# A change to a kernel

A Trainium2 kernel in raw Bass. Each change is traced through the code before it is run; then its result is given, and at the end why.

## The inputs

From the reference program:

~~~python
D_MODEL = 1024
BATCH = 1
SEQ = 256
DEPTH = 2
N_MIXERS = 2
HEAD_DIM = 64
N_HEADS = D_MODEL // HEAD_DIM
N_KV = 4
GQA = N_HEADS // N_KV
ROT_DIM = HEAD_DIM // 4
ROPE_THETA = 500000.0
NORM_EPS = 1e-6
Q_W = N_HEADS * HEAD_DIM
KV_W = N_KV * HEAD_DIM
CMP_LEN = 32
CMP_STRIDE = 16
CMP_HID = 4 * HEAD_DIM
SEL_BLOCK = 64
SEL_COUNT = 8
WINDOW = 256
NSA_Q_BLOCK = 32
NSA_IN = 2 * Q_W + 6 * KV_W + 3 * N_HEADS
MOBA_BLOCK = 256
MOBA_TOPK = 3
MOBA_Q_BLOCK = 8
MOBA_IN = 2 * Q_W + 2 * KV_W
N_A = (DEPTH + 1) // 2
N_B = DEPTH // 2
DEPTH_2 = 1
FFN_HIDDEN = 2816
FFN_RESIDUAL_WEIGHT = 0.5
MLA_HEADS = 8
MLA_NOPE_DIM = 64
MLA_ROPE_DIM = 32
MLA_V_DIM = 64
Q_LORA_RANK = 192
KV_LORA_RANK = 128
ROPE_THETA_2 = 10000.0
MAX_POS_OFFSET = 1024
FOX_HEADS = 8
FOX_HEAD_DIM = 64
FOX_WIDTH = FOX_HEADS * FOX_HEAD_DIM
FOX_BF_MIN = 1.0
FOX_BF_MAX = 6.0
MLA_WIDTH = MLA_HEADS * MLA_V_DIM
Q_BLOCK = 128
RMS_EPS = 1e-6
IN_WIDTH = sum(IN_SPLIT_SIZES)
_drawn_inputs = setup_inputs
def setup_inputs(seed=0):
    out = dict(first_inputs(seed))
    for name, value in second_inputs(seed + 1).items():
        if name != "x":
            out[name + "_2"] = value
    return out
def setup_inputs(seed=0):
    import zlib
    import numpy as np
    out = dict(_drawn_inputs(seed))
    spreads = {}
    factors = {'norm_g': 8.0,
     'ada_b': 5.153,
     'nsa_q_norm': 8.0,
     'nsa_k_norm': 8.0,
     'nsa_cmp_pe': 7.2,
     'nsa_cmp_b1': 8.0,
     'nsa_gate_b': 8.0,
     'moba_q_norm': 8.0,
     'moba_k_norm': 8.0,
     'ffn1_norm_2': 6.582,
     'mix_norm_2': 8.0,
     'mla_q_lat_norm_2': 8.0,
     'mla_kv_lat_norm_2': 22.754,
     'mla_q_nope_gain_2': 22.884,
     'mla_q_rope_gain_2': 27.446,
     'mla_k_nope_gain_2': 21.895,
     'mla_k_rope_gain_2': 32.736,
     'fox_q_gain_2': 8.0,
     'fox_k_gain_2': 8.0,
     'b_gate_2': 64.0,
     'ffn2_norm_2': 25.868}
    for name, (base, spread) in spreads.items():
        noise = np.random.default_rng([zlib.crc32(name.encode()), seed]).standard_normal(out[name].shape)
        drawn = base * np.exp(spread * noise) if base else spread * noise
        out[name] = __import__('jax').numpy.asarray(drawn.astype(out[name].dtype))
    for name, factor in factors.items():
        out[name] = (out[name] * factor).astype(out[name].dtype)
    return out
~~~

## The kernel

This version passes the check below. Parts that the changes do not touch are left out, as marked.

~~~python
import numpy as np
import concourse.bass as bass
from concourse import mybir
from concourse.alu_op_type import AluOpType as ALU
from contextlib import ExitStack
F32, F32R, I32 = mybir.dt.float32, mybir.dt.float32r, mybir.dt.int32
ACT = mybir.ActivationFunctionType
AX = mybir.AxisListType
P = 128
D = 1024
S = 256
TT = S // P
KT = D // P
HD = 64
# ... lines 15 to 44 left out
def unit_list():
    ada = lambda i, n0, n1: units_of([(f"ada{i}_{n}", KT, 512, False) for n in range(n0, n1)])
    ffn = lambda i: units_of([(f"ffn{i}_up{n}", KT, 512, True) for n in range(FT // 2)]
                             + [(f"ffn{i}_down{n}", FT, 512, True) for n in range(2)])
    one = lambda name, k=KT, n=512, split=True: units_of([(name, k, n, split)])
    two = lambda name, k=KT: one(f"{name}0", k) + one(f"{name}1", k)
    z, out, out2 = two("moba_z"), two("nsa_out"), two("moba_out")
    a, b = ada(0, 4, 6) + ada(1, 0, 4), ada(1, 4, 6)
# ... lines 53 to 59 stand in the diff
             + [kcvc[0]] + early[0:2] + [kcvc[1]] + early[2:4] + [kskw[0]] + early[4:6] + [kskw[1]] + early[6:8]
             + kcvc[2:] + kskw[2:] + heads
             + one("nsa_vsvw") + nsa
             + two("moba_q") + one("moba_kv") + z[:Z_FIRST] + moba
             + ffn(1)
             + one("mix_lat", KT, LAT) + one("fox_q") + one("fox_k") + one("fox_v")
             + one("mla_qn", 2) + one("mla_qr", 2, 256) + one("mla_kn", 1) + one("mla_v", 1)
             + two("gate_mla") + two("gate_fox") + two("br_fox", KT // 2) + two("br_mla", KT // 2) + two("mix_out")
             + ffn(2))
    units, at = [], 0
# ... lines 70 to 74 left out
    at, out = 0, {}
# ... lines 76 to 117 left out
    def at(self, key=0):
        return self.sem, self.values[key] if self.counted else 0
    def now(self):
        return self.sem, self.n
class Lane:
    def __init__(self, eng):
        self.eng, self.met = eng, {}
    def wait_ge(self, sem, value):
        if self.met.get(sem.name, 0) < value:
            self.eng.wait_ge(sem, value)
            self.met[sem.name] = value
class Rehearsal:
    def then_inc(self, sem, by):
        return self
    def wait_ge(self, sem, value):
        return self
# ... lines 134 to 138 left out
def program(nc, wts, cols_d, rows_d, const_d, pos_d, gate_bias_d, x_d, out_d):
    units, _ = unit_list()
    of, size = {}, {}
    for u, (name, _, _, n, _, kt, _) in enumerate(units):
# ... lines 143 to 147 left out
    with ctx:
# ... lines 149 to 151 left out
        def signal(name, by=1):
            signals.append(Signal(ctx.enter_context(nc.semaphore(name)), by))
            return signals[-1]
# ... lines 155 to 158 left out
        ada = sb("ada", [P, 2, 3 * KT])
        h_hi, h_lo = (sb(n, [P, KT, S], F32R) for n in ("h_hi", "h_lo"))
        scr = sb("scr", [P, TT, D])
# ... lines 162 to 165 left out
        tmp = [sb(f"tmp{i}", [P, 512]) for i in range(2)]
        banks = [ctx.enter_context(nc.psum_tensor(f"bank{i}", [P, 512], F32)) for i in range(8)]
# ... lines 168 to 219 left out
        o_hi, o_lo = (qs[:, :, :].rearrange("p (k i) s -> p i k s", i=2)[:, i, :, :] for i in range(2))
# ... lines 221 to 256 left out
        rounded, rested, streamed = (signal(n) for n in ("w_rounded", "w_rested", "w_streamed"))
        dve_step, act_step, pool_step = (signal(n) for n in ("dve_step", "act_step", "pool_step"))
        masks_done = signal("masks_done")
        filled, zeroed, cond_done, turns_reduced, cos_reduced, sin_done, cos_done, tables_done = (
            signal(n) for n in ("filled", "zeroed", "cond_done", "turns_reduced", "cos_reduced", "sin_done",
                                "cos_done", "tables_done"))
        ada_direct = signal("ada_direct")
        ada_scaled, ada_summed, ada_mac, ada_turned, ada_cols, ada_done, gate_row_done = (
# ... lines 265 to 272 stand in the diff
                                "heads_turned", "heads_placed", "mix_placed"))
        parity_even, parity_odd, tokens_paired, flat_done, cmp_used, gelu_done, cmp_down, kc_squared, kc_normed = (
            signal(n) for n in ("parity_even", "parity_odd", "tokens_paired", "flat_done", "cmp_used", "gelu_done",
                                "cmp_down", "kc_squared", "kc_normed"))
        kc_power, kc_doubled, kc_turned, kc_placed, vc_done, c_scored, c_masked, c_shifted, c_exped = (
            signal(n) for n in ("kc_power", "kc_doubled", "kc_turned", "kc_placed", "vc_done", "c_scored", "c_masked",
                                "c_shifted", "c_exped"))
        c_turned, pc_done, kc_rounded = signal("c_turned"), signal("pc_done"), signal("kc_rounded")
        gate_biased, gate_tanh, gates_turned, gates_done, z_tanh, z_done, v_done = (
            signal(n) for n in ("gate_biased", "gate_tanh", "gates_turned", "gates_done", "z_tanh", "z_done",
                                "v_done"))
        m_scored, m_reduced, shift_done, shift_first = (
            signal(n) for n in ("m_scored", "m_reduced", "shift_done", "shift_first"))
        scored, masked, shifted, exped, divided, p_turned, p_copied, valued = (
            signal(n) for n in ("scored", "masked", "shifted", "exped", "divided", "p_turned", "p_copied", "valued"))
        o_gated, o_rounded, o_rested, o_evicted, o_summed, o_turned, heads_rounded = (
            signal(n) for n in ("o_gated", "o_rounded", "o_rested", "o_evicted", "o_summed", "o_turned",
                                "heads_rounded"))
        y_gated, x_added, silu_done, act_done, a_rounded, a_rested = (
# ... lines 292 to 361 left out
        def head_items(w, scale, v0, kt0):
            return [dict(q=lambda t, h=h: q2_t[0:w, h, t * P:(t + 1) * P], k=lambda n, h=h: k2_t[0:w, h, 0:n],
                         v=lambda j, h=h: tokv2[:, j, v0 + h // 2 * P:v0 + (h // 2 + 1) * P], scale=scale,
                         out=o_acc[:, (h % 2) * S:(h % 2 + 1) * S],
                         close=kt0 + h // 2 if h % 2 else None, st=[stat(TT) for _ in range(4)])
                    for h in range(8)]
        mix_items = head_items(FK, 1.0, 512, 4) + head_items(MQ, MQ ** -0.5, 0, 0)
        parts = ((0, QL), (QL, KVL), (QL + KVL, MR))
        lat_ms, lat_rs = stat(TT * 3), stat(TT * 3)
        lat_v = (tmp[0], tmp[1], tmp[0])
        lat_cols = ((0, P, col("q_lat")[:, 0:1]), (P, QL - P, col("q_lat")[:, 1:2]), (QL, KVL, col("kv_lat")))
        def turned_tile(t, kp):
            return banks[((6, 7), (4, 5))[t][kp // 2]], kp % 2 * S
        direct = {0: (), 1: (3,), 2: (0,), 3: ()}
        last_row = {0: KT - 1, 1: KT - 3, 2: KT - 1, 3: KT - 1}
        def turned_x(i, kp):
            return banks[4 + (kp if i == 0 else kp % 3)]
        def tensor(e):
            w = Lane(e)
            def linear(name, pair, lhs, ready, tokens_out, free, k0=0, late=lambda k: [], between=None):
                hi, lo = lhs
                kts, n = size[name]
                pb, k = pairs[pair], 0
                for j, u in enumerate(of[name]):
                    m, wh, wl = units[u][2], w_hi[place[u] % NSPLIT], w_lo[place[u] % NSPLIT]
                    w.wait_ge(*rounded.at(u))
                    w.wait_ge(*rested.at(u))
                    for kk in range(m):
                        for at in ready(k0 + k + kk):
                            w.wait_ge(*at)
                    if j == 0:
                        for at in free:
                            w.wait_ge(*at)
                    for t in range(TT if tokens_out else 0):
                        for kk, q, p in [(a, 0, b) for a in range(m) for b in range(2)] + [(a, 1, 0) for a in range(m)]:
                            xs = (hi, lo)[q][:, k0 + k + kk, t * P:(t + 1) * P]
                            for at in late(k + kk) if q else ():
                                w.wait_ge(*at)
                            mm = e.matmul(pb[t][:, 0:n], xs, (wh, wl)[p][:, kk * n:(kk + 1) * n],
                                          start=(k + kk == 0 and q == 0 and p == 0),
                                          stop=(k + kk == kts - 1 and q == 1))
                        mm.then_inc(*streamed((u, t)))
                        if between and t == 0:
                            between(j)
                    for kk in range(0 if tokens_out else m):
                        for b in range(n // P):
                            o = pb[b // 2][:, (b % 2) * S:(b % 2) * S + S]
                            xs = [z[:, k0 + k + kk, :] for z in (hi, lo)]
                            ws = [z[:, kk * n + b * P:kk * n + (b + 1) * P] for z in (wh, wl)]
                            for i, (p, q) in enumerate(((0, 0), (0, 1), (1, 0))):
                                mm = e.matmul(o, ws[p], xs[q], start=(k + kk == 0 and i == 0 and b % 2 == 0),
                                              stop=(k + kk == kts - 1 and i == 2 and (b % 2 == 1 or b == n // P - 1)),
                                              skip_group_check=True)
                    if not tokens_out:
                        mm.then_inc(*streamed((u, 1)))
                    k += m
                    yield j
            def whole(steps):
                for _ in steps:
                    pass
            def turn(bank, pieces):
                w.wait_ge(*eye_in.at())
                for o, src in pieces:
                    mm = e.transpose(bank[0:int(np.prod(src.shape[1:])), o:o + src.shape[0]], src, ident)
                return mm
            def ada_columns(c, bank, free):
                acc, n = ada_acc[(c // 2 if c < 4 else c) % 2], c % 6
                w.wait_ge(*eye_in.at())
                w.wait_ge(*(ada_mac.at((c, last_row[c])) if c < 4 else ada_summed.at((c, KT - 1))))
# ... lines 431 to 450 left out
            def norm_turns(i, free, kps=range(KT // 2)):
                for kp in kps:
# ... lines 453 to 456 left out
                    turn(b, [(kk * S + t * P, scr[:, t, (2 * kp + kk) * P:(2 * kp + kk + 1) * P])
                             for kk in range(2) for t in range(TT)]).then_inc(*x_turned((i, kp)))
            def plain_turns(i, kps, stage, free):
                for kp in kps:
# ... lines 461 to 463 left out
                    w.wait_ge(*(free[kp] if kp < 3 else h_rested.at((i, 1))))
                    turn(b, [(kk * S + t * P, x[:, t, (2 * kp + kk) * P:(2 * kp + kk + 1) * P])
                             for kk in range(2) for t in range(TT)]).then_inc(*x_turned((i, kp)))
            def h_of(i):
                return lambda k: [z.at((i, k, 1) if i == 1 else (i, k)) for z in (h_rounded, h_rested)]
            def q_turns(name, p2, bank, free):
                w.wait_ge(*hn_roped.at((name, 1, 0)))
                w.wait_ge(*hn_scaled.at((name, 1, 0)))
                w.wait_ge(*free)
                c0 = int(name[-1]) * 512 + p2 * 2 * P
                turn(bank, [((pp * TT + tt) * P, tokq[:, tt, c0 + pp * P:c0 + (pp + 1) * P])
                            for pp in range(2) for tt in range(TT)]).then_inc(*heads_turned((name, p2)))
            def k_turns(name, br, bank, free):
                w.wait_ge(*hn_roped.at((name, 1, len(hn[name]["parts"]) - 1)))
                w.wait_ge(*hn_scaled.at((name, 1, len(hn[name]["parts"]) - 1)))
                w.wait_ge(*free)
                turn(bank, [((g2 * TT + tt) * P, tokk[:, tt, br * S + g2 * P:br * S + (g2 + 1) * P])
                            for g2 in range(2) for tt in range(TT)]).then_inc(*heads_turned((name, br)))
# ... lines 482 to 519 left out
            def maxima_scores(s, n, free):
# ... lines 521 to 524 left out
                w.wait_ge(*heads_placed.at(("nsa_kskw", 1) if s == "nsa" else ("moba_kv", 0)))
# ... lines 526 to 555 left out
            def pair_attention(s, v_ready, bank_free, hook):
                n, ov = len(slots[s]), values_of(s)
                def values(i, x):
                    it, p = slots[s][i]["items"][x], soft_t[x]
                    w.wait_ge(*exped.at((s, i, x, 1)))
# ... lines 561 to 576 left out
                for i in range(n + 3):
# ... lines 578 to 586 left out
                    if pr is not None:
                        w.wait_ge(*(o_summed.at((s, i - 2)) if s == "nsa" else o_gated.at((s, pr))))
# ... lines 589 to 648 left out
            for i in range(2):
                w.wait_ge(*parity_even.at(1))
                w.wait_ge(*parity_odd.at(1))
                w.wait_ge(*ada_done.at((0, 1)))
                w.wait_ge(*spread.at((0, 1 + i)))
# ... lines 654 to 670 left out
            for k in compress_up(1, banks[2], gelu_done.at((0, 1))):
                if k == 8:
                    w.wait_ge(*kc_doubled.at())
                    w.wait_ge(*kc_normed.at())
                    turn(banks[5], [(0, kc2[:, :, :].rearrange("p a d -> p (a d)"))]).then_inc(*kc_turned())
# ... lines 676 to 694 left out
            for j in linear("nsa_z1", 1, (h_hi, h_lo), h_of(0), False, [m_reduced.at(("nsa", 6))]):
                for n in range(12 + 2 * j, 14 + 2 * j) if j < 3 else ():
                    maxima_scores("nsa", n, filling_free("nsa", n, first))
                if j < 2:
                    compressed_scores(j, (banks[5], banks[6]),
                                      (c_masked.at(0) if j else m_reduced.at(("nsa", 9)),))
                if j == 2:
                    ada_columns(4, banks[0], z_done.at(("nsa_z0", 1)))
                if j == 3:
# ... lines 704 to 710 stand in the diff
                w.wait_ge(*rounded.at(u))
                w.wait_ge(*rested.at(u))
                for at in free:
                    w.wait_ge(*at)
                for kk in range(m):
                    xs = [z[:, k + kk, t * P:(t + 1) * P] for z in (hi, lo)]
                    ws = [z[:, kk * n:(kk + 1) * n] for z in (wh, wl)]
                    for i, (q, p) in enumerate(((0, 0), (0, 1), (1, 0))):
                        if q == 1 or i == 0:
                            w.wait_ge(*ready(k + kk, t)[q])
# ... lines 721 to 726 stand in the diff
                if i == 1:
                    ada_columns(5, banks[0], pc_done.at(1))
                if i in (1, 2, 3):
                    for n in range(16 + 2 * i, 18 + 2 * i):
# ... lines 731 to 744 stand in the diff
            def tile_turns(t, free):
                for kp in range(KT // 2):
                    w.wait_ge(*x_scaled.at((1, kp // 2, t)))
                    w.wait_ge(*free[kp // 2])
# ... lines 749 to 763 stand in the diff
                    if t == 0 and j == 3:
                        tile_turns(1, [y_gated.at(("nsa", 1, 0)), y_gated.at(("nsa", 1, 1))])
                    tile_products("moba_q0", j, t, 1, (h_hi, h_lo), h_tile, y_gated.at(("nsa", 0, 1)))
            whole(linear("moba_q1", 0, (h_hi, h_lo), h_of(1), True, [o_gated.at(("nsa", 3)), ada_cols.at(9)]))
# ... lines 768 to 779 stand in the diff
                            [hn_scaled.at(("moba_kv", 1, 0)), v_done.at(("moba", 1))]):
                for n in range(max(4 * j - 4, 0), 4 * j):
                    maxima_scores("moba", n, filling_free("moba", n, first))
            outs2 = [linear("moba_out0", 1, (o_hi, o_lo), o_two("moba"), True, [z_done.at(("moba_z1", 1))]),
                     linear("moba_out1", 0, (o_hi, o_lo), o_two("moba"), True,
                            [o_rested.at(("moba", 3)), o_evicted.at(("moba", 3))])]
            def moba_hook(i):
# ... lines 787 to 829 left out
            for j in linear("fox_q", 1, (h_hi, h_lo), h_of(3), True, [x_added.at(("ffn1", 1, 1))]):
                if j == 3:
                    w.wait_ge(*const_in.at())
                    w.wait_ge(*f_done.at())
                    w.wait_ge(*h_rested.at((3, 3)))
# ... lines 835 to 838 left out
                    w.wait_ge(*diag_done.at((3, 1)))
                    e.matmul(b[:, S:2 * S], ones, diag[:, :, :].rearrange("p t s -> p (t s)"), start=True,
                             stop=True).then_inc(*f_summed())
            for j in linear("fox_k", 0, (h_hi, h_lo), h_of(3), True, [lat_in.at(1)]):
                if j == 1:
                    for i, (c0, n, _) in enumerate(lat_cols):
# ... lines 845 to 848 left out
                        turn(b, [(tt * P, lat[:, tt, c0:c0 + n]) for tt in range(TT)]).then_inc(*lat_turned(i))
# ... lines 850 to 915 left out
        def scalar(e):
            w = Lane(e)
            ahead = [0]
            def rounds(u, more=3):
                while ahead[0] <= min(u + more, len(units) - 1):
                    v = ahead[0]
                    ahead[0] += 1
                    if v in place:
                        i, c = place[v], units[v][2] * units[v][3]
                        w.wait_ge(*fetched[v % NRAW].at(v))
                        if i >= NSPLIT:
                            w.wait_ge(*streamed.at((split[i - NSPLIT], 1)))
                        e.activation(w_hi[i % NSPLIT][:, 0:c], raw[v % NRAW][:, 0:c],
                                     ACT.Copy).then_inc(*rounded(v))
            def copy(out, src, **more):
                return e.activation(out, src, ACT.Copy, **more)
            def square_half(i, t, j, *after):
                for at in after:
                    w.wait_ge(*at)
                w.wait_ge(*squared.now())
                e.activation(squares[:, t, :], x[:, t, j * 512:(j + 1) * 512], ACT.Square, scale=D ** -0.5,
                             accum_out=halves[i][:, j * TT + t:j * TT + t + 1]).then_inc(*squared((i, t, j)))
            def norm_scales(i, *after):
                w.wait_ge(*norm_power.at(i))
                for at in after:
                    w.wait_ge(*at)
                for j in range(2):
                    for t in range(TT):
                        half = slice(j * 512, (j + 1) * 512)
                        copy(scr[:, t, half], x[:, t, half], scale=norm_rs[i][:, t:t + 1]).then_inc(*x_scaled((i, j, t)))
            def norm_spreads(kps):
                sc, sh = ada[:, 0, KT:2 * KT], ada[:, 0, 0:KT]
                for kp in kps:
                    w.wait_ge(*ada_cols.at(kp // 2))
                    w.wait_ge(*ada_done.at((0, kp // 2)))
                    w.wait_ge(*x_turned.at((0, kp)))
                    for kk in range(2):
                        k = 2 * kp + kk
                        e.activation(h_hi[:, k, :], turned_x(0, kp)[:, kk * S:(kk + 1) * S], ACT.Identity,
                                     bias=sh[:, k:k + 1], scale=sc[:, k:k + 1]).then_inc(*h_rounded((0, k)))
                    if kp > 1:
                        w.wait_ge(*h_rested.at((0, 2 * kp - 3)))
# ... lines 958 to 961 left out
                    act.then_inc(*spread((0, kp)))
            def norm_rounds(i, kps=range(KT // 2), scale=None):
                for kp in kps:
                    k = 2 * kp
                    for kk in range(2):
                        w.wait_ge(*cols_in.at())
                        w.wait_ge(*x_turned.at((i, kp)))
                        copy(h_hi[:, k + kk, :], turned_x(i, kp)[:, kk * S:(kk + 1) * S],
                             scale=scale[:, k + kk:k + kk + 1]).then_inc(*h_rounded((i, k + kk)))
            def head_squares(name, *after):
# ... lines 972 to 975 left out
                for tt in range(TT):
# ... lines 977 to 979 left out
                    e.activation(by_head(squares[:, tt, 0:c], d), by_head(h["pair"][tt][:, 0:c], d), ACT.Square,
                                 scale=rs_head[:, tt:tt + 1] if name.startswith("fox") else
# ... lines 982 to 991 left out
            def copied_squares(name, *after):
# ... lines 993 to 997 left out
                for tt in range(TT):
                    w.wait_ge(*(keys_copied if name == "mla_kn" else hn_copied).at((name, tt)))
                    e.activation(by_head(squares[:, tt, 0:c], d), dst(tt), ACT.Square,
                                 scale=d ** -0.5).then_inc(*hn_squared((name, tt)))
            def q_places(name, gain, p2, bank):
# ... lines 1003 to 1005 left out
                for i, here in enumerate(HALVES):
                    copy(qs[here, h:h + 4, :].rearrange("p (k i) s -> p i k s", i=2)[:, i, :, :],
                         bank[here, :].rearrange("p (k s) -> p k s", k=2),
                         scale=col(gain)[here, :]).then_inc(*heads_rounded((name, p2, i)))
            def k_places(name, gain, br, bank):
                w.wait_ge(*heads_turned.at((name, br)))
                for i, here in enumerate(HALVES):
                    for there in HALVES:
                        copy(kh[there, :, br, :].rearrange("p (k i) s -> p i k s", i=2)[:, i, :, :],
                             bank[here, :].rearrange("p (k s) -> p k s", k=2),
                             scale=col(gain)[here, :]).then_inc(*heads_rounded((name, br, i)))
            def scale_chunk(c, j):
# ... lines 1018 to 1020 left out
                for kk in range(units[u][2]):
# ... lines 1022 to 1025 left out
                    copy(ada_acc[c % 2][:, :] if k == 0 else src, src,
                         scale=cond[:, k:k + 1]).then_inc(*ada_scaled((c, k)))
            def z_half(name, pair, i):
# ... lines 1029 to 1032 left out
                e.activation(v[:, :], pairs[pair][i][:, :], ACT.Tanh, scale=0.5).then_inc(*z_tanh((name, i)))
# ... lines 1034 to 1036 left out
            def first_shifts(s):
                for x_, it in enumerate(slots[s][0]["items"]):
                    w.wait_ge(*m_reduced.at(last_filling(s, it["heads"][1])))
# ... lines 1040 to 1043 left out
            def pair_attention(s, hook):
                n = len(slots[s])
                for i in range(n + 3):
                    for x in range(2 if i < n else 0):
# ... lines 1048 to 1050 left out
                        e.activation(soft_t[x][:, 0:2 * S], banks[4 + x][:, :], ACT.Exp,
                                     scale=HD ** -0.5).then_inc(*exped((s, i, x, 0)))
                        w.wait_ge(*scored.at((s, i, x, 1)))
                        e.activation(soft_t[x][:, 2 * S:3 * S], banks[6][:, x * S:(x + 1) * S], ACT.Exp,
                                     scale=HD ** -0.5).then_inc(*exped((s, i, x, 1)))
                    hook(i, 0)
                    pr = slots[s][i - 2]["close"] if 0 <= i - 2 < n else None
                    if pr is not None:
                        w.wait_ge(*(o_gated if s == "nsa" else o_turned).at((s, pr)))
                        src = gated[:, :, :] if s == "nsa" else banks[0][:, :].rearrange("p (k s) -> p k s", k=2)
                        copy(o_hi[:, 2 * pr:2 * pr + 2, :], src).then_inc(*o_rounded((s, pr)))
                    hook(i, 1)
            def attention(s, items, sm, pt, hook):
                n = len(items)
                for i in range(n + 6):
# ... lines 1066 to 1078 left out
                    if 0 <= i - 1 < n:
                        j = i - 1
                        m, it = sm[j % 4], items[j]
                        _, ng, su, _ = it["st"]
                        w.wait_ge(*shifted.at((s, j)))
                        for t, (c0, c1) in enumerate(((0, P), (P, 3 * P))):
                            e.activation(m[:, c0:c1], m[:, c0:c1], ACT.Exp, bias=ng[:, t:t + 1], scale=it["scale"],
                                         accum_out=su[:, t:t + 1]).then_inc(*exped((s, j, t)))
# ... lines 1087 to 1117 left out
            for tt in range(TT):
                w.wait_ge(*streamed.at((of["nsa_kcvc"][-1], tt)))
                w.wait_ge(*parity_even.at(tt))
                copy(by_parity[:, tt, :, 1, :], by_head(pairs[0][tt][:, :], HD),
                     scale=con("parity")[:, 1:2]).then_inc(*parity_odd(tt))
# ... lines 1123 to 1135 left out
            def gelu(i):
# ... lines 1137 to 1139 left out
                for j in range(2):
                    e.activation(hid[:, i, j, :, 0:NCMP], banks[2][:, j * P:j * P + NB].rearrange(
                        "p (g n) -> p g n", g=NKV), ACT.Gelu_apprx_tanh,
                        bias=col(f"b1_{i}")[:, j:j + 1]).then_inc(*gelu_done((i, j)))
# ... lines 1144 to 1163 left out
            e.activation(gate_lin[:, :], gate_lin[:, :], ACT.Tanh, scale=0.5).then_inc(*gate_tanh())
# ... lines 1165 to 1185 left out
            def compressed_weights(tt):
                w.wait_ge(*c_shifted.at(tt))
                dst = scr[:, tt, 512:1024].rearrange("p (r g a n) -> p g r a n", r=4, g=2, a=2)
                for gp in range(2):
                    e.activation(dst[:, gp, :, :, :],
                                 scr[:, tt, gp * S:(gp + 1) * S].rearrange("p (r a n) -> p r a n", r=4, a=2),
                                 ACT.Exp, scale=HD ** -0.5).then_inc(*c_exped((tt, gp)))
# ... lines 1193 to 1209 left out
            def nsa_hook(i, step):
                if step == 0 and i == 0:
                    compressed_copy(1, banks[0])
                    z_half("nsa_z1", 1, 0)
                    z_half("nsa_z1", 1, 1)
                if step == 1 and i < 8:
                    for k in (2 * i, 2 * i + 1):
# ... lines 1217 to 1224 stand in the diff
                w.wait_ge(*c_turned.at(1))
                for j in range(2):
                    half = slice(j * 512, (j + 1) * 512)
# ... lines 1228 to 1256 stand in the diff
            head_squares("moba_q0", squared.at((1, 1, 1)))
            for u in of["moba_q1"]:
                rounds(u)
            head_squares("moba_q1", hn_summed.at(("moba_q0", 1)))
            for u in of["moba_kv"]:
                rounds(u)
            for tt in range(TT):
                w.wait_ge(*streamed.at((of["moba_kv"][-1], tt)))
# ... lines 1265 to 1298 left out
            def feed_forward(f, i, p0):
                a_hi, _ = ffn_a[f]
# ... lines 1301 to 1326 left out
            for tt in range(TT):
                w.wait_ge(*streamed.at((of["mix_lat"][-1], tt)))
                w.wait_ge(*norm_power.at(3))
                copy(lat[:, tt, :], pairs[0][tt][:, 0:LAT], scale=norm_rs[3][:, tt:tt + 1]).then_inc(*lat_in(tt))
            w.wait_ge(*squared.at((3, 1, 1)))
# ... lines 1332 to 1336 left out
            for j, u in enumerate(of["fox_q"]):
                rounds(u)
                if j == 1:
# ... lines 1340 to 1343 left out
                    e.activation(s1, s1, ACT.Ln, bias=1.0).then_inc(*f_logged())
# ... lines 1345 to 1353 left out
            def mix_places(name, dst, w_, h, bank, gain, *after):
# ... lines 1355 to 1358 left out
                copy(dst[0:w_, h:h + 2, :].rearrange("p k t -> p (k t)"), bank[0:w_, :],
                     scale=gain[0:w_, :]).then_inc(*mix_placed((name, h)))
# ... lines 1361 to 1368 left out
            for tt in range(TT):
                w.wait_ge(*streamed.at((of["fox_v"][-1], tt)))
                copy(tokv2[:, tt, 512:1024], pairs[1][tt][:, :],
                     scale=norm_rs[3][:, tt:tt + 1]).then_inc(*v_done(("fox", tt)))
# ... lines 1373 to 1389 left out
            def gate_tanhs(j):
                w.wait_ge(*half_b_done.at())
                for k in range(4 * j, 4 * j + 4):
                    w.wait_ge(*g_scaled.at((j, k % 4 // 2)))
                    e.activation(gate2[:, k, :], gate2[:, k, :], ACT.Tanh, bias=half_b[:, k:k + 1],
                                 scale=0.5).then_inc(*g_tanh(k))
# ... lines 1396 to 1411 left out
            for j in range(2):
                for i in range(2):
# ... lines 1414 to 1418 left out
                    copy(h_hi[:, k:k + 2, :], v, scale=0.5).then_inc(*m_rounded(k // 2))
            residual("mix", ["mix_out0", "mix_out1"], 4, hn_summed.at(("mla_kn", 1)), col("ffn2"))
            feed_forward(2, 4, 0)
        def vector(e):
            w = Lane(e)
            ahead = [0]
            def rests(u, more=2):
                while ahead[0] <= min(u + more, len(units) - 1):
                    v = ahead[0]
                    ahead[0] += 1
                    if v in place:
                        i, c = place[v], units[v][2] * units[v][3]
                        w.wait_ge(*rounded.at(v))
                        e.tensor_tensor(w_lo[i % NSPLIT][:, 0:c], raw[v % NRAW][:, 0:c],
                                        w_hi[i % NSPLIT][:, 0:c].bitcast(F32), ALU.subtract).then_inc(*rested(v))
# ... lines 1434 to 1437 left out
            def norm_means(i):
                for t in range(TT):
                    for j in range(2):
                        w.wait_ge(*squared.at((i, t, j)))
                e.scalar_tensor_tensor(norm_ms[i], halves[i][:, 0:TT], EPS, halves[i][:, TT:2 * TT], ALU.add,
                                       ALU.add).then_inc(*norm_mean(i))
# ... lines 1444 to 1446 left out
            def norm_diag(i):
                w.wait_ge(*const_in.at())
                w.wait_ge(*norm_power.at(i))
                for t in range(TT):
                    e.tensor_scalar(diag[:, t, :], ident, norm_rs[i][:, t:t + 1], None,
                                    ALU.mult).then_inc(*diag_done((i, t)))
            def spread_rests(*kps):
                for kp in kps:
                    w.wait_ge(*h_rounded.at((0, 2 * kp + 1)))
                    w.wait_ge(*spread.at((0, kp)))
                    e.tensor_tensor(h_lo[:, 2 * kp:2 * kp + 2, :], tmp[kp % 2][:, :].rearrange("p (k t) -> p k t", k=2),
                                    h_hi[:, 2 * kp:2 * kp + 2, :].bitcast(F32),
                                    ALU.subtract).then_inc(*h_rested((0, 2 * kp), (0, 2 * kp + 1)))
            def norm_rests(i, gain, ks=range(KT)):
                for k in ks:
                    b = banks[4 + k // 2 % 3][:, (k % 2) * S:(k % 2 + 1) * S]
                    w.wait_ge(*h_rounded.at((i, k | 1)))
                    e.scalar_tensor_tensor(h_lo[:, k, :], b, gain[:, k:k + 1], h_hi[:, k, :].bitcast(F32), ALU.mult,
                                           ALU.subtract).then_inc(*h_rested((i, k)))
# ... lines 1466 to 1626 left out
            def attention(s, items, sm, hook):
                n, mask = len(items), con("causal")
                w.wait_ge(*const_in.at())
                for i in range(n + 6):
# ... lines 1631 to 1636 left out
                    if 0 <= i - 1 < n:
                        j = i - 1
                        it, bank, m = items[j], banks[4 + j % 2], sm[j % 4]
                        mx, ng, _, _ = it["st"]
# ... lines 1641 to 1647 left out
                    if 0 <= i - 2 < n:
                        _, _, su, rc = items[i - 2]["st"]
# ... lines 1650 to 1653 left out
                        e.tensor_scalar(ng, mx, -it["scale"], None, ALU.mult).then_inc(*shifted((s, j)))
# ... lines 1655 to 1868 left out
            def nsa_hook(i, step_):
                if step_ == 1 and i == 0:
                    compressed_factors(0)
                    compressed_factors(1)
                    z_products("nsa_z1", 1, 1, 0)
                    z_products("nsa_z1", 1, 1, 1)
                if step_ == 1 and i == 2:
                    ada_column(5, banks[0])
                if step_ == 1 and i in (1, 2, 3):
# ... lines 1878 to 1883 stand in the diff
                    rests(of["nsa_out0"][i // 2 - 1], 0)
                if step_ == 1 and i == 8:
                    rests(of["nsa_out1"][1], 0)
            pair_attention("nsa", nsa_hook)
            for at in (gate_row_done.at(5), z_done.at(("nsa_z1", 1)), x_in.at()):
                w.wait_ge(*at)
            def half_gated(j, tt):
                w.wait_ge(*streamed.at((of[f"nsa_out{j}"][-1], tt)))
                if j:
                    w.wait_ge(*x_added.at(("nsa", 0, tt)))
                e.tensor_tensor(tmp[tt][:, :], pairs[1 + j][tt][:, :], gate_row[:, j * 512:(j + 1) * 512],
                                ALU.mult).then_inc(*y_gated(("nsa", j, tt)))
            def half_added(j, tt):
                o = x[:, tt, j * 512:(j + 1) * 512]
                w.wait_ge(*y_gated.at(("nsa", j, tt)))
                e.tensor_tensor(o, o, tmp[tt][:, :], ALU.add).then_inc(*x_added(("nsa", j, tt)))
            def tile_mean(t):
                for j in range(2):
                    w.wait_ge(*squared.at((1, t, j)))
                e.scalar_tensor_tensor(norm_ms[1][:, t:t + 1], halves[1][:, t:t + 1], EPS,
                                       halves[1][:, TT + t:TT + t + 1], ALU.add, ALU.add).then_inc(*norm_mean((1, t)))
            def tile_modulate(t, kp):
                bank, at = turned_tile(t, kp)
                w.wait_ge(*ada_done.at((1, kp // 2)))
                w.wait_ge(*x_turned.at((1, t, kp | 1)))
                if kp > 1:
                    w.wait_ge(*h_rested.at((1, 2 * kp - 3, t)))
                for kk in range(2):
                    k, o = 2 * kp + kk, kp % 2 * S + kk * P
                    mod = e.tensor_scalar(tmp[t][:, o:o + P], bank[:, at + kk * P:at + (kk + 1) * P],
                                          ada[:, 1, KT + k:KT + k + 1], ada[:, 1, k:k + 1], ALU.mult, ALU.add)
                mod.then_inc(*modulated((1, t, kp)))
            def tile_rest(t, kp):
                k, here = 2 * kp, slice(t * P, (t + 1) * P)
                w.wait_ge(*h_rounded.at((1, k, t)))
                e.tensor_tensor(h_lo[:, k:k + 2, here], tmp[t][:, kp % 2 * S:(kp % 2 + 1) * S].rearrange(
# ... lines 1920 to 1955 stand in the diff
            for j, u in enumerate(of["moba_q1"]):
                rests(u)
                if j == 0:
                    head_sums("moba_q0")
                if j == 3:
                    head_scales("moba_q0")
            for j, u in enumerate(of["moba_kv"]):
# ... lines 1963 to 2179 left out
        def gpsimd(e):
# ... lines 2181 to 2185 left out
            def rope(v, cs, sn, n, dim, done, key, *after):
                half = dim // 2
# ... lines 2188 to 2299 left out
        def sync(e):
            w = Lane(e)
            def fetch(u):
                _, _, m, n, _, _, at = units[u]
# ... lines 2304 to 2337 left out
            for j in range(2):
                for tt in range(TT):
                    half = slice(j * 512, (j + 1) * 512)
# ... lines 2341 to 2343 left out
        for engine in (tensor, scalar, vector, gpsimd, sync):
# ... lines 2345 to 2404 left out
    for name, k, m, n, _, _, at in units:
# ... lines 2406 to 2451 left out
    at = np.arange(NKV)[:, None] * CPAD + np.arange(NCMP)[None, :]
# ... lines 2453 to 2469 left out
~~~

## The check

Each version is built for the chip and then run in the instruction-level simulator with its race detector on. The run must end, and the outputs must be finite and agree with the reference within bounds. A version can fail by a data race, a semaphore race, a deadlock, NaN or inf, wrong values, a read of memory that it has not written, or a refusal by the build. The simulator fills memory that was never written with NaN and refuses most reads of bytes that still belong to an earlier tile.

## Change 1, to the kernel above

~~~diff
--- before.py
+++ after.py
@@ -53,7 +53,7 @@
     heads = one("nsa_q0") + one("cmp_w1_0", CJ, 256, False) + one("nsa_q1")
     heads += one("nsa_gate", KT, P) + one("cmp_w1_1", CJ, 256, False)
     nsa = (in_turn(one("nsa_z0") + one("nsa_z1"), a[:8]) + a[8:14] + out[0:1] + a[14:18] + out[1:2] + a[18:22]
-           + out[2:3] + a[22:] + out[4:6] + out[3:4] + out[6:])
+           + out[2:3] + a[22:] + out[4:7] + out[3:4] + out[7:])
     moba = in_turn(b[:3], z[Z_FIRST:]) + b[3:] + out2[0:3] + out2[4:5] + out2[3:4] + out2[5:]
     early, kcvc, kskw = ada(0, 1, 2) + ada(0, 3, 4), one("nsa_kcvc"), one("nsa_kskw")
     order = (ada(0, 0, 1) + ada(0, 2, 3)
@@ -265,8 +265,8 @@
             signal(n) for n in ("ada_scaled", "ada_summed", "ada_mac", "ada_turned", "ada_cols", "ada_done",
                                 "gate_row_done"))
         x_scaled, keys_copied = signal("x_scaled"), signal("keys_copied")
-        squared, norm_mean, norm_power, diag_done, x_turned, modulated, spread, h_rounded, h_rested = (
-            signal(n) for n in ("squared", "norm_mean", "norm_power", "diag_done", "x_turned", "modulated",
+        squared, norm_mean, norm_power, diag_done, x_turned, modulated, act_modulated, spread, h_rounded, h_rested = (
+            signal(n) for n in ("squared", "norm_mean", "norm_power", "diag_done", "x_turned", "modulated", "act_modulated",
                                 "h_spread", "h_rounded", "h_rested"))
         hn_copied, hn_squared, hn_summed, hn_power, hn_scaled, hn_roped, heads_turned, heads_placed, mix_placed = (
             signal(n) for n in ("hn_copied", "hn_squared", "hn_summed", "hn_power", "hn_scaled", "hn_roped",
@@ -704,7 +704,6 @@
                     compressed_turns(0, banks[1], z_done.at(("nsa_z0", 1)))
             o_of = lambda s: lambda k: [o_rounded.at((s, k)), o_rested.at((s, k))]
             o_two = lambda s: lambda k: [o_rounded.at((s, k // 2)), o_rested.at((s, k // 2))]
-            outs = [linear("nsa_out1", 2, (o_hi, o_lo), o_two("nsa"), True, [exped.at(("nsa", 7, 1, 1))])]
             def tile_products(name, j, t, pair, lhs, ready, *free):
                 (hi, lo), (kts, n), u = lhs, size[name], of[name][j]
                 m, k, wh, wl = units[u][2], units[u][1], w_hi[place[u] % NSPLIT], w_lo[place[u] % NSPLIT]
@@ -721,6 +720,9 @@
                         mm = e.matmul(pairs[pair][t][:, 0:n], xs[q], ws[p], start=(k + kk == 0 and i == 0),
                                       stop=(k + kk == kts - 1 and i == 2))
                 mm.then_inc(*streamed((u, t)))
+            def out_products(half, j, t):
+                free = [exped.at(("nsa", 7, 1, 1))] if half else [z_done.at(("nsa_z1", 1)), m_reduced.at(("nsa", 23))]
+                tile_products(f"nsa_out{half}", j, t, 1 + half, (o_hi, o_lo), lambda k, _: o_two("nsa")(k), *free)
             def nsa_hook(i):
                 if i == 0:
                     compressed_turns(1, banks[0], gate_row_done.at(4))
@@ -731,14 +733,13 @@
                         maxima_scores("nsa", n, filling_free("nsa", n, first))
                 for t in range(TT):
                     if i in ((4, 6, 8), (5, 7, 8))[t]:
-                        tile_products("nsa_out0", i // 2 - 2, t, 1, (o_hi, o_lo),
-                                      lambda k, _: o_two("nsa")(k), z_done.at(("nsa_z1", 1)), m_reduced.at(("nsa", 23)))
+                        out_products(0, i // 2 - 2, t)
                 if i in (4, 6):
                     ada_columns(4 + i // 2, banks[0], o_gated.at(("nsa", i // 2 - 2)))
                 if i in (8, 10):
                     ada_columns(4 + i // 2, banks[6], ada_cols.at(8) if i == 10 else exped.at(("nsa", 7, 1, 1)))
-                if i in (9, 10):
-                    next(outs[0])
+                for j, t in {9: ((0, 0), (0, 1)), 10: ((1, 0), (2, 0))}.get(i, ()):
+                    out_products(1, j, t)
             pair_attention("nsa", [v_done.at(("nsa", 1)), zeroed.at(3), pc_done.at(1)],
                            [[[m_reduced.at(("nsa", 17)), c_masked.at(1)]] * 3, [m_reduced.at(("nsa", 17)), pc_done.at(0)],
                             lambda pr: ada_cols.at(5 + min(pr, 2)) if pr else gate_row_done.at(5)], nsa_hook)
@@ -749,15 +750,15 @@
                     turn(turned_tile(t, kp)[0], [(turned_tile(t, kp)[1] + kk * P,
                                                   scr[:, t, (2 * kp + kk) * P:(2 * kp + kk + 1) * P])
                                                  for kk in range(2)]).then_inc(*x_turned((1, t, kp)))
-            for t in range(TT):
-                for half, j in ((0, 3), (1, 2), (1, 3)):
-                    tile_products(f"nsa_out{half}", j, t, 1 + half, (o_hi, o_lo), lambda k, _: o_two("nsa")(k))
+            for half, j, t in ((0, 3, 0), (1, 3, 0), (1, 1, 1), (1, 2, 1), (0, 3, 1)):
+                out_products(half, j, t)
             def residual(s, names, first_pair, lhs, ready, free, i=None, turned=()):
                 for j, name in enumerate(names):
                     for step in linear(name, (first_pair + j) % 2, lhs, ready, True, free[j]):
                         if i and j == 1 and step == 1:
                             plain_turns(i, (0, 1), s, turned)
             tile_turns(0, [ada_cols.at(9), o_evicted.at(("nsa", 7))])
+            out_products(1, 3, 1)
             h_tile = lambda k, t: [h_rounded.at((1, k, t)), h_rested.at((1, k, t))]
             for t in range(TT):
                 for j in range(4):
@@ -768,12 +769,12 @@
             whole(linear("moba_kv", 1, (h_hi, h_lo), h_of(1), True, [hn_scaled.at(("moba_q0", 1, 0))]))
             for j in linear("moba_z0", 0, (h_hi, h_lo), h_of(1), True, [hn_scaled.at(("moba_q1", 1, 0))]):
                 if j == 1:
-                    q_turns("moba_q0", 0, banks[5], modulated.at((1, 1, 3)))
-                    q_turns("moba_q0", 1, banks[6], modulated.at((1, 1, 3)))
+                    q_turns("moba_q0", 0, banks[5], act_modulated.at((1, 1, 3)))
+                    q_turns("moba_q0", 1, banks[6], act_modulated.at((1, 1, 3)))
                 if j == 2:
-                    q_turns("moba_q1", 0, banks[4], modulated.at((1, 1, 3)))
+                    q_turns("moba_q1", 0, banks[4], act_modulated.at((1, 1, 3)))
                     q_turns("moba_q1", 1, banks[5], heads_placed.at(("moba_q0", 0)))
-            k_turns("moba_kv", 0, banks[7], modulated.at((1, 1, 3)))
+            k_turns("moba_kv", 0, banks[7], act_modulated.at((1, 1, 3)))
             first = {0: heads_placed.at(("moba_q0", 1)), 1: heads_placed.at(("moba_kv", 0)),
                      2: heads_placed.at(("moba_q1", 0)), 3: heads_placed.at(("moba_q1", 1))}
             for j in linear("moba_z1", 1, (h_hi, h_lo), h_of(1), True,
@@ -1217,8 +1218,8 @@
                         scale_chunk(6 + k // 4, k % 4)
                 if step == 1 and i in (2, 4, 6):
                     rounds(of["nsa_out0"][i // 2 - 1], 0)
-                if step == 1 and i == 7:
-                    rounds(of["nsa_out0"][3], 0)
+                if step == 1 and i in (7, 8):
+                    rounds(of[f"nsa_out{i - 7}"][3], 0)
             pair_attention("nsa", nsa_hook)
             def tile_scales(t):
                 w.wait_ge(*norm_power.at((1, t)))
@@ -1228,29 +1229,42 @@
                     copy(scr[:, t, half], x[:, t, half], scale=norm_rs[1][:, t:t + 1]).then_inc(*x_scaled((1, j, t)))
             def tile_round(t, kp):
                 k, here = 2 * kp, slice(t * P, (t + 1) * P)
-                w.wait_ge(*modulated.at((1, t, kp)))
+                w.wait_ge(*(act_modulated if kp % 2 else modulated).at((1, t, kp)))
                 copy(h_hi[:, k:k + 2, here], tmp[t][:, kp % 2 * S:(kp % 2 + 1) * S].rearrange(
                     "p (k t) -> p k t", k=2)).then_inc(*h_rounded((1, k, t), (1, k + 1, t)))
+            def tile_modulate(t, kp):
+                bank, at = turned_tile(t, kp)
+                w.wait_ge(*ada_cols.at(6 + kp // 2))
+                w.wait_ge(*ada_done.at((1, kp // 2)))
+                w.wait_ge(*x_turned.at((1, t, kp)))
+                if kp > 1:
+                    w.wait_ge(*h_rested.at((1, 2 * kp - 3, t)))
+                for kk in range(2):
+                    k, o = 2 * kp + kk, kp % 2 * S + kk * P
+                    mod = e.activation(tmp[t][:, o:o + P], bank[:, at + kk * P:at + (kk + 1) * P], ACT.Identity,
+                                       bias=ada[:, 1, k:k + 1], scale=ada[:, 1, KT + k:KT + k + 1])
+                mod.then_inc(*act_modulated((1, t, kp)))
             q0, free_squares = of["moba_q0"], hn_summed.at(("nsa_q1", 1))
-            rounds(of["nsa_out1"][3], 0)
             rounds(q0[0], 0)
             square_half(1, 0, 0, free_squares, x_added.at(("nsa", 0, 0)))
             square_half(1, 0, 1, x_added.at(("nsa", 1, 0)))
             rounds(q0[1], 0)
             tile_scales(0)
+            tile_modulate(0, 1)
             tile_round(0, 0)
+            tile_round(0, 1)
             square_half(1, 1, 0, x_added.at(("nsa", 0, 1)))
             rounds(q0[2], 0)
-            tile_round(0, 1)
+            tile_modulate(0, 3)
+            tile_round(0, 2)
+            tile_round(0, 3)
             square_half(1, 1, 1, x_added.at(("nsa", 1, 1)))
             rounds(q0[3], 0)
-            tile_round(0, 2)
             tile_scales(1)
-            tile_round(0, 3)
-            tile_round(1, 0)
-            tile_round(1, 1)
-            tile_round(1, 2)
-            tile_round(1, 3)
+            for kp in (1, 3):
+                tile_modulate(1, kp)
+                tile_round(1, kp - 1)
+                tile_round(1, kp)
             rounds(of["moba_q1"][0], 0)
             for u in of["moba_q0"]:
                 rounds(u)
@@ -1878,6 +1892,10 @@
                     maxima("nsa", *range(16 + 2 * i, 18 + 2 * i))
                 if step_ == 1 and i == 8:
                     rests(of["nsa_out1"][0], 0)
+                if step_ == 0 and i == 9:
+                    rests(of["nsa_out1"][2], 0)
+                if step_ == 1 and i == 9:
+                    rests(of["nsa_out0"][3], 0)
                 if step_ == 1 and i in (4, 6, 8, 10):
                     ada_column(4 + i // 2, banks[6 if i > 6 else 0])
                 if step_ == 1 and i in (3, 5, 7):
@@ -1920,36 +1938,31 @@
                     "p (k t) -> p k t", k=2), h_hi[:, k:k + 2, here].bitcast(F32),
                                 ALU.subtract).then_inc(*h_rested((1, k, t), (1, k + 1, t)))
             q0 = of["moba_q0"]
-            rests(q0[0], 0)
+            rests(of["nsa_out1"][3], 0)
             half_gated(0, 0)
             half_added(0, 0)
+            rests(q0[0], 0)
             half_gated(1, 0)
             half_added(1, 0)
-            half_gated(0, 1)
             tile_mean(0)
-            half_added(0, 1)
             rests(q0[1], 0)
             tile_modulate(0, 0)
+            half_gated(0, 1)
+            tile_rest(0, 0)
+            tile_rest(0, 1)
+            half_added(0, 1)
+            rests(q0[2], 0)
+            tile_modulate(0, 2)
             half_gated(1, 1)
-            tile_rest(0, 0)
+            tile_rest(0, 2)
             half_added(1, 1)
-            tile_modulate(0, 1)
-            tile_modulate(0, 2)
-            tile_rest(0, 1)
-            rests(q0[2], 0)
+            tile_rest(0, 3)
             tile_mean(1)
-            tile_rest(0, 2)
-            tile_modulate(0, 3)
             rests(q0[3], 0)
-            tile_rest(0, 3)
-            tile_modulate(1, 0)
-            tile_modulate(1, 1)
-            tile_rest(1, 0)
-            tile_rest(1, 1)
-            tile_modulate(1, 2)
-            tile_modulate(1, 3)
-            tile_rest(1, 2)
-            tile_rest(1, 3)
+            for kp in (0, 2):
+                tile_modulate(1, kp)
+                tile_rest(1, kp)
+                tile_rest(1, kp + 1)
             rests(of["moba_q1"][0], 0)
             for u in of["moba_q0"]:
                 rests(u)
~~~

### Trace

1. The diff in order, no judgement.
 - `nsa` unit order: out units become out1_0, out1_1, out1_2, out0_3, out1_3. This sets the `w_hi`/`w_lo` slots and the `raw` order.
 - A new signal `act_modulated`.
 - Tensor: the generator `outs` goes. `out_products` issues out1 tile by tile at i = 9 and 10, then after the loop, with (1,3,1) after `tile_turns(0)`.
 - Tensor: `q_turns` and `k_turns` wait for `act_modulated.at((1, 1, 3))` before banks 4 to 7.
 - Scalar: rounding at i = 7 and 8. A new `tile_modulate` takes kp 1 and 3, reading PSUM and writing `tmp[t]`.
 - Vector: `rests` at i = 9, the order of the half gates and rests, and modulation for kp 0 and 2 only.

2. Accumulation order. `start` holds at k+kk == 0 and `stop` at k+kk == 7. Tile 0 of out1 runs j = 0 (i = 9), 1, 2 (i = 10), 3. Tile 1 runs 0 (i = 9), 1, 2, 3. Out0 runs j = 0, 1, 2 in the hook, then 3, for each tile. Each output has its own bank `pairs[1 + half][t]`, each first product has `start`, and none is repeated or lost.

3. Can the split slots deadlock? NSPLIT's line is left out, but `for t in range(TT)` over `for j in range(4)` on moba_q0 needs four units resident before any t = 1 product, so NSPLIT is at least 4. Take 4. `rounds` waits for `streamed.at((split[i - NSPLIT], 1))`:
 - out1_2 waits for out0_1 t1 (PE i = 7);
 - out0_3 waits for out0_2 t1 (PE i = 8);
 - out1_3 waits for out1_0 t1 (PE i = 9);
 - q0_0 waits for out1_1 t1, q0_1 for out1_2 t1, q0_2 for out0_3 t1, q0_3 for out1_3 t1.
 Scalar at i = 7 waits for PE i = 8. That PE product needs `o_rounded` pair 2, issued by scalar at i = 7 before `hook(i, 1)`, and exps of slot 7, also earlier. Scalar at i = 8 waits for PE i = 9, whose out1_0 needs pair 0 and `rests(out1[0])` at vector i = 8. No printed cycle.

4. Vector rests for these: out1_1 at i = 8, out1_2 at i = 9 step 0, out0_3 at i = 9 step 1, out1_3 after the loop. Unit order is the same order. PE uses out1_2 at i = 10 and out0_3 afterwards. Each has `rested.at(u)` in `tile_products`. The raw fetch lines are left out.

5. Tail cycle check. PE issues (0,3,0), (1,3,0), (1,1,1), (1,2,1), (0,3,1), turns of tile 0, then (1,3,1). Scalar's `rounds(q0[0], 0)` is met at (1,1,1). Vector's `half_gated(0, 1)` needs only (0,3,1), and `half_gated(1, 1)` needs (1,3,1), which follows turns that need `x_scaled((1, 1, 0))`; scalar issues those without needing tile 1. `tile_modulate(0, 3)` waits for `h_rested((1, 3, 0))`, from `tile_rest(0, 1)`, placed before `half_added(0, 1)`, while scalar has already issued `tile_round(0, 1)` before `square_half(1, 1, 0, ...)`. It makes progress.

6. Is `tmp[0]` overwritten while the gates still use it? Scalar's write for kp = 1 follows `x_turned((1, 0, 1))`, which follows `x_scaled`, `norm_power`, `norm_mean`, `squared((1, 0, 1))` and `x_added(("nsa", 1, 0))`. The last gate read is done. For kp = 3 the columns 256 to 511 are reused: `h_rested.at((1, 3, t))` follows both the round and the rest of kp = 1. Tile 1 has the same chain through `x_added(("nsa", 1, 1))`. Closed.

7. Operand legality and producers of `ada`. `bias=ada[:, 1, k:k + 1]` and `scale=ada[:, 1, KT + k:...]` are [128,1] fp32 pointers, legal for ACTIVATE, with a PSUM source and SBUF output. The waits name `ada_cols.at(6 + kp // 2)` (6 and 7) and `ada_done((1, kp // 2))`. The scale-plus-bias arithmetic matches the old MULT, ADD.

8. PSUM banks of the split modulation. `turned_tile` gives tile 0 kp = 0 bank 6 at column 0, kp = 1 bank 6 at column 256, kp = 2 and 3 bank 7; for tile 1, banks 4 and 5. Vector's kp = 0 waits for `ada_done((1, 0))` and `x_turned((1, 0, 0 | 1))`. Scalar's kp = 1 waits for `ada_cols.at(6)`, `ada_done((1, 0))` and `x_turned((1, 0, 1))`. Both gates open on the same increment. Does anything order the two reads of bank 6? Vector never waits for `act_modulated`, and scalar's `tile_modulate(0, 1)` precedes `tile_round(0, 0)`, the only line that would wait for `modulated((1, 0, 0))`. Nothing orders them. All 128 partitions are read by both, so every quadrant is shared.

9. Do read pairs matter? The Trainium skill's page on PSUM says ScalarE and VectorE on one bank and quadrant at once raise a collision, reads against reads included, even for disjoint columns, and readers mostly get wrong data. The kernel elsewhere keeps them apart: `norm_rests` waits for `h_rounded.at((i, k | 1))`, both halves of the bank, and scalar waits for `parity_even.at(tt)` before reading `pairs[0][tt]`. In the old version only vector read the turned banks.

10. Other pairs: kp = 2 on vector and kp = 3 on scalar share bank 7. Scalar's kp = 3 waits for `h_rested((1, 3, 0))` and vector's kp = 2 for `h_rested((1, 1, 0))`; neither orders one read after the other. Tile 1 repeats this in banks 4 and 5: scalar issues `tile_modulate(1, kp)` before `tile_round(1, kp - 1)`.

11. Does moving the turn waits to `act_modulated` expose vector's last read? `modulated((1, 1, 2))` on bank 5 precedes `h_rounded((1, 4, 1))`, which PE met in moba_q0 tile 1 before `q_turns`. Bank 4 is covered likewise. Closed.

12. Weighing: order, slots, `tmp` and accumulation hold on the printed lines. The unordered scalar and vector reads of banks 6, 7, 4 and 5 stand open, and occur at the same released semaphore. The forecast is a PSUM bank conflict reported as a data race; the remaining doubt is whether the detector counts two reads.

Verdict before the run: it fails with a data race (chance of passing: 36 in 100).

### Result

The version failed with a data race.

~~~text
PsumBankConflict: PSUM bank conflict (core 0): Activation READ(bank6) and the earlier DVE READ(bank6) both use PSUM bank 6, partitions 0-31, and nothing orders them: the earlier instruction is DVE instruction #312 and engine Activation is only synchronized with DVE instructions through #309.
Prior Instruction I-8681 : DVE TensorScalarPtr out=[dt.float32@tmp0_set+128:[[512, 128], [1, 128]]] in=[dt.float32@bank6_set+128:[[512, 128], [1, 128]], dt.float32@ada_set+33:[[48, 128], [1, 1]], dt.float32@ada_set+25:[[48, 128], [1, 1]]] op0=AluOpType.mult reverse0=False op1=AluOpType.add reverse1=False apply_transpose=False is_tensor_scalar_addr=False is_scalar_tensor_tensor=False is_tensor_tensor_scan=False negate_second_output=False  update:S[modulated]++1
Current Instruction I-6906 : ACT Activation wait:S[x_turned]>=6 out=[dt.float32@tmp0_set+256:[[512, 128], [1, 128]]] in=[dt.float32@bank6_set+256:[[512, 128], [1, 128]], dt.float32@ada_set+26:[[48, 128], [1, 1]], dt.float32@ada_set+34:[[48, 128], [1, 1]], 0] func=ActivationFunctionType.Identity 
~~~

## Trying a fix

Steps 8 and 10 found this. DVE #312, the `modulated` increment of `tile_modulate(0, 0)`, read bank 6; Activation, synchronized only through #309, read it for kp = 1 after `x_turned` 6. Scalar's `tile_modulate` must wait for `modulated` of kp - 1, covering banks 6, 7, 4 and 5.

~~~diff
--- before.py
+++ after.py
@@ -1236,4 +1236,5 @@
                 bank, at = turned_tile(t, kp)
                 w.wait_ge(*ada_cols.at(6 + kp // 2))
+                w.wait_ge(*modulated.at((1, t, kp - 1)))
                 w.wait_ge(*ada_done.at((1, kp // 2)))
                 w.wait_ge(*x_turned.at((1, t, kp)))
~~~

Each scalar read of a turned bank now follows vector's last read of that bank, for kp = 1 and 3 of both tiles. No cycle shows: vector's kp = 0 needs nothing from scalar's kp = 1, and its kp = 2 needs only rounds that scalar issues before kp = 3. The remaining risk is a fault later in the run that the first one hid, perhaps in the left-out lines or the new weight order. Chance of passing: 87 in 100.

The patched version passed the check.

The passing run confirms the wait and shows no second fault; the patched version was not run on a chip. It cures the fault and gives up the overlap of the two engines' reads within a bank. "must wait" is too strong: a bank for each kp would also separate them. "needs only rounds" is false: vector's kp = 2 also waits for `ada_done` and `x_turned`, neither of which needs scalar's kp = 3.

## Why change 1 failed

The deciding rule comes from the message and from the Trainium skill's PSUM page: two engines may not use one bank and quadrant at once, reads against reads included, even at disjoint columns. Before the change Vector alone read the turned banks, in its own queue order. By that page, reads that overlap on a chip raise an error and mostly return wrong data.

The trace in hindsight. Step 8 decided it, with step 9 giving the rule. One phrase is false. Step 5 says scalar issues the scales "without needing tile 1", but `rounds(q0[0], 0)` and `rounds(q0[1], 0)` precede `tile_scales(0)` and, with NSPLIT taken as 4, wait for the tile 1 products (1,1,1) and (1,2,1). Tensor issues both before the turns, so no cycle follows. Step 3 rested on left-out lines: the value of NSPLIT and the slot that closes pair 2. The result settles the doubt of step 12: the detector counts two reads. The bank 7, 4 and 5 pairs of step 10 were not reported; the patched version orders them as well.

To carry over. When a PSUM access moves from one engine to another, list for each bank and quadrant which engines read or write it. Where two engines share one, look for a chain of waits that orders their accesses, in either direction. A shared producer wait does not order the two consumers, and neither disjoint columns nor read-only use makes an unordered pair safe.
